# A change to a kernel

A Trainium2 kernel in raw Bass. Each change is traced through the code before it is run; then its result is given, and at the end why.

## The inputs

From the reference program:

~~~python
D_MODEL = 1024
BATCH = 1
SEQ = 1024
DEPTH = 2
DEC_BATCH = 1
DEC_SEQ = 32
PAST_LEN = 1024
CHUNK = 64
N_MEM = 256
NORM_EPS = 1e-6
NEG_INF = -1e30
N_EVEN = (DEPTH + 1) // 2
N_ODD = DEPTH // 2
GLA_HEADS = 4
GLA_DK = 64
GLA_DV = 128
GLA_QK = GLA_HEADS * GLA_DK
GLA_V = GLA_HEADS * GLA_DV
GLA_LR = 16
GLA_TAU = 16.0
SWA_HEADS = 8
SWA_KV_HEADS = 2
SWA_GROUP = SWA_HEADS // SWA_KV_HEADS
SWA_HD = 64
WINDOW = 128
WIN_CHUNKS = WINDOW // CHUNK
N_BUCKETS = 32
MAX_DIST = 128
AB_SIZES = (GLA_QK, GLA_QK, GLA_V, GLA_V, GLA_LR, SWA_HEADS * SWA_HD, SWA_KV_HEADS * SWA_HD, SWA_KV_HEADS * SWA_HD)
AB_SPLIT = tuple(int(s) for s in np.cumsum(AB_SIZES)[:-1])
AB_IN = int(sum(AB_SIZES))
AB_OUT = GLA_V + SWA_HEADS * SWA_HD
RW_HD = 64
RW_HEADS = D_MODEL // RW_HD
RW_DECAY_LORA = 64
RW_A_LORA = 64
RW_G_LORA = 128
RW_LN_EPS = 64e-5
X_HEADS = 4
X_HD = D_MODEL // X_HEADS
D_FF = ((8 * D_MODEL + 3 * 256 - 1) // (3 * 256)) * 256
f32 = jnp.float32
~~~

The reference program's inputs, by name, type and shape:

~~~text
x_prompt: float32 [1, 1024, 1024]
x_sample: float32 [1, 32, 1024]
cache_swa_k: float32 [1, 1, 128, 2, 64]
cache_swa_v: float32 [1, 1, 128, 2, 64]
state_gla: float32 [1, 1, 4, 64, 128]
state_rwkv: float32 [1, 1, 16, 64, 64]
state_shift: float32 [1, 1, 1024]
cache_mem_k: float32 [2, 1, 256, 4, 256]
cache_mem_v: float32 [2, 1, 256, 4, 256]
mem_prompt: float32 [1, 256, 1024]
rel_bias: float32 [32, 8]
norm_mix: float32 [2, 1024]
norm_xattn: float32 [2, 1024]
norm_ffn: float32 [2, 1024]
norm_mem: float32 [2, 1024]
norm_final: float32 [1024]
ab_w_in: float32 [1, 1024, 2320]
gla_w_a2: float32 [1, 16, 256]
gla_b_a: float32 [1, 256]
gla_onorm: float32 [1, 128]
swa_sink: float32 [1, 8]
ab_w_out: float32 [1, 1024, 1024]
rw_mu: float32 [1, 6, 1024]
rw_wr: float32 [1, 1024, 1024]
rw_wk: float32 [1, 1024, 1024]
rw_wv: float32 [1, 1024, 1024]
rw_wo: float32 [1, 1024, 1024]
rw_w0: float32 [1, 1024]
rw_w1: float32 [1, 1024, 64]
rw_w2: float32 [1, 64, 1024]
rw_a0: float32 [1, 1024]
rw_a1: float32 [1, 1024, 64]
rw_a2: float32 [1, 64, 1024]
rw_g1: float32 [1, 1024, 128]
rw_g2: float32 [1, 128, 1024]
rw_kk: float32 [1, 1024]
rw_ka: float32 [1, 1024]
rw_rk: float32 [1, 16, 64]
rw_lnx_w: float32 [1, 1024]
rw_lnx_b: float32 [1, 1024]
xa_wq: float32 [2, 1024, 1024]
xa_wk: float32 [2, 1024, 1024]
xa_wv: float32 [2, 1024, 1024]
xa_wo: float32 [2, 1024, 1024]
ffn_w1: float32 [2, 1024, 2816]
ffn_w3: float32 [2, 1024, 2816]
ffn_w2: float32 [2, 2816, 1024]
~~~

## The kernel

This version passes the check below. Parts that the changes do not touch are left out, as marked.

~~~python
from contextlib import ExitStack, contextmanager
import numpy as np
import concourse.bass as bass
from concourse import mybir
F32 = mybir.dt.float32
F32R = mybir.dt.float32r
ALU = mybir.AluOpType
ACT = mybir.ActivationFunctionType
AX = mybir.AxisListType
ds = bass.ds
P = 128
D = 1024
# ... lines 13 to 15 left out
TOK = SEQ + DEC
# ... lines 17 to 19 left out
NCH = TOK // C
# ... lines 21 to 24 left out
HD = 64
# ... lines 26 to 30 left out
PAIRS = RH // 2
# ... lines 32 to 54 left out
def three_passes(nc, outs, lhs, rhs, start, stop):
    (lh, ll), (rh, rl) = lhs, rhs
    for n, (l, r) in enumerate(((lh, rh), (lh, rl), (ll, rh))):
# ... lines 58 to 63 left out
def gla(nc, ps, a, o, ab, gate, y, x, ones, ident):
    PB = BLK // C
    with ExitStack() as ctx:
        sb = lambda s, *shape: ctx.enter_context(nc.sbuf_tensor(f"gl_{s}", [P, *shape], F32))
        sem = lambda s: ctx.enter_context(semaphore(nc, f"gl_{s}"))
# ... lines 69 to 72 left out
        mask, keep, gain, eps, one = sb("mask", P), sb("keep", BLK), sb("gain", 1), sb("eps", 1), sb("one", 1)
        sq, rsg = sb("sq", GLA_HEADS, BLK), sb("rs", GLA_HEADS, BLK)
        z_in, qk_in, v_in, g_in = ([sem(f"{s}_in{i}") for i in range(2)] for s in ("z", "qk", "v", "g"))
# ... lines 76 to 81 left out
        squares, sums, logs, scales, gated, normed, done, stored = (
            sem(s) for s in ("squares", "sums", "logs", "scales", "gated", "normed", "done", "stored"))
        A, G, S, Y, TOTAL = 0, 2, 3, 5, 7
        block = ctx.enter_context(nc.Block())
        two = lambda d, r, b: d[r:r + 2 * P, columns(b)].rearrange("(a p) t -> p a t", p=P)
        four = lambda r, b: ab[r:r + 4 * P, columns(b)].rearrange("(h p) t -> p h t", p=P)
        halves = (slice(0, HD), slice(HD, P))
        old, new = (lambda c: 2 if c == NPC else c % 2), (lambda c: 3 if c == NPC else (c + 1) % 2)
        by_chunk = lambda t: t.rearrange("r p (c t) -> r p c t", t=C)
        chunks = lambda b: slice(b * PB, (b + 1) * PB)
        @block.sync
        def _(sp):
# ... lines 94 to 108 left out
            def load_g(b):
                if b >= 2:
                    sp.wait_ge(done, b - 1)
                sp.dma_start(sg[:, b % 2], four(R_G, b)).then_inc(g_in[b % 2], 16)
            def store(n, src):
                dst = (o["p_gla"], o["s_gla"])[n][0, 0].rearrange("(p h) a b -> h a p b", h=2)
                for h, r in enumerate(halves):
                    sp.dma_start(dst[h], state[r, src]).then_inc(stored, 16)
# ... lines 117 to 121 left out
            for h, r in enumerate(halves):
# ... lines 123 to 135 left out
        def _(pool):
# ... lines 137 to 141 left out
            for b in range(BLOCKS):
# ... lines 143 to 152 left out
                for h, r in enumerate(halves):
# ... lines 154 to 159 left out
        def _(pe):
# ... lines 161 to 175 left out
            def scan(c):
# ... lines 177 to 180 left out
                for p, r in enumerate(halves):
# ... lines 182 to 217 left out
        def _(dve):
# ... lines 219 to 228 left out
            def queries(b):
# ... lines 230 to 234 left out
                for h, r in enumerate(halves):
# ... lines 236 to 263 left out
            for c in range(NCH):
# ... lines 265 to 278 left out
                if b and r == 9:
                    dve.wait_ge(normed, b)
                    dve.wait_ge(gated, b)
                    bend(b - 1, 0, GLA_HEADS).then_inc(done, 1)
            b = BLOCKS - 1
            dve.wait_ge(gated, BLOCKS)
# ... lines 285 to 290 left out
        def _(act):
# ... lines 292 to 324 left out
                nc.scalar.activation(sq[:, h0:h1], y[:, h0:h1, columns(b)], ACT.Square).then_inc(squares, 1)
            def log(b, h, bank):
                act.wait_ge(sums, GLA_HEADS * b + h + 1)
                if b:
                    act.wait_ge(normed, b)
                nc.scalar.activation(rsg[:, h], ps[:, bank, 0:BLK], ACT.Ln, bias=eps[:], scale=1.0 / P).then_inc(logs, 1)
            def scale(b, h0, h1):
                act.wait_ge(logs, GLA_HEADS * b + h1)
                nc.scalar.activation(rsg[:, h0:h1], rsg[:, h0:h1], ACT.Exp, scale=-0.5).then_inc(scales, 1)
            def silu(b):
                act.wait_ge(g_in[b % 2], 16 * (b // 2 + 1))
                nc.scalar.activation(sg[:, b % 2], sg[:, b % 2], ACT.Silu).then_inc(gated, 1)
            soft(0)
            grow(0)
            kv_(0)
            for c in range(NCH):
                if c + 1 < NCH:
                    kv_(c + 1)
                leave(c)
                b, r = c // PB, c % PB
                if b and r == 0:
                    square(b - 1, 0, GLA_HEADS)
                if b and 1 <= r <= GLA_HEADS:
                    log(b - 1, r - 1, TOTAL)
                if b + 1 < BLOCKS:
                    if r == 1:
                        soft(b + 1)
                    if r == 5:
                        grow(b + 1)
                if b and r == 6:
                    scale(b - 1, 0, GLA_HEADS)
                if b and r == 7:
                    silu(b - 1)
                if b == BLOCKS - 1 and r == 9:
                    silu(b)
                    nc.scalar.preload_act_table_set(LN_EXP)
            b = BLOCKS - 1
            square(b, 0, 1)
            square(b, 1, 2)
            for h in range(GLA_HEADS):
                log(b, h, h)
                scale(b, h, h + 1)
                if h + 2 < GLA_HEADS:
                    square(b, h + 2, h + 3)
def delta_scan(nc, ps, a, ra_d, g_d, kbt_d, vt_d, tt_d, dec, y, p_out, s_out, x, x_d, ln, ident):
    N, SLOTS = NPC + 1, 3
    with ExitStack() as ctx:
        sb = lambda s, *shape: ctx.enter_context(nc.sbuf_tensor(f"ds_{s}", [P, *shape], F32))
        sem = lambda s: ctx.enter_context(semaphore(nc, f"ds_{s}"))
# ... lines 374 to 392 stand in the diff
        two = lambda n: (0, 0) if n == 0 else (1 + (n - 1) // 2, (n - 1) % 2)
        last = lambda l: 2 * l
# ... lines 395 to 405 stand in the diff
        def _(sp):
            sp.dma_start(of_head[:], a["c_heads"][1]).then_inc(heads_in, 16)
            sp.dma_start(by_pair(turned[:, 0]), a["state_rwkv"][0, 0].rearrange("h i j -> i h j")).then_inc(init_in, 16)
            for l in range(LOADS):
                if l >= SLOTS:
                    sp.wait_ge(y_done, last(l - SLOTS) + 1)
                c, w = chunks(l)
                for t, d in ((g_in, g_d), (ra_in, ra_d)):
                    sp.dma_start(t[:, l % SLOTS, :, 0:w, :], d[:, :, c:c + w, :].rearrange("p r c x -> r p c x"))\
# ... lines 415 to 422 stand in the diff
                    sp.dma_start(v[h * HD:h * HD + C, l % SLOTS, :, 0:w, :],
                                 vt_d[:, h * C:(h + 1) * C, c:c + w, :].rearrange("p s c x -> s p c x"))\
                        .then_inc(rest_in[l % SLOTS], 16)
                if l == SLOTS:
                    sp.dma_start(x[:], x_d.rearrange("(k p) t -> p k t", p=P)).then_inc(x_in, 16)
                if 6 <= l < 14:
                    j, s, h = (l - 6) // 4, (l - 6) // 2 % 2, l % 2
                    sp.dma_start(ln[s * HD:(s + 1) * HD, j, h::2], (a["rw_lnx_w"][0], a["rw_lnx_b"][0])[j]
                                 .rearrange("(q s h d) -> s h d q", s=2, h=2, d=HD)[s, h]).then_inc(ln_in, 16)
            sp.wait_ge(end_out, 2)
            for n, dst in enumerate((p_out, s_out)):
                sp.dma_start(dst.rearrange("h i j -> i h j"), by_pair(turned[:, n])).then_inc(stored, 16)
            sp.wait_ge(stored, 32)
            sp.wait_ge(x_in, 16)
            sp.wait_ge(ln_in, 128)
        @block.gpsimd
        def _(pool):
            for l in range(LOADS):
                if l >= SLOTS:
                    pool.wait_ge(y_done, last(l - SLOTS) + 1)
                elif l:
                    clear(nc.gpsimd, l)
                if l < SLOTS:
                    pool.wait_ge(tt_cleared[l], 1)
                c, w = chunks(l)
                s, got = l % SLOTS, tt_in[l % SLOTS]
                for odd in range(2):
                    for h in range(2):
                        r = odd * HD + h * C
                        for sub in range(w):
                            pool.dma_start(tt[r:r + C, s, sub, :, h, C:HD], tt_d[odd, h, :, :, c + sub, :]).then_inc(got, 16)
        @block.tensor
        def _(pe):
            pe.wait_ge(init_in, 16)
            for p in range(PAIRS):
                mm = nc.tensor.transpose(ps[:, 7, p * HD:(p + 1) * HD], turned[:, 0, p, :], ident[0:HD, 0:HD])
            mm.then_inc(init_turned, 1)
            side = (slice(0, HD), slice(HD, P))
            def z_part(q, lhs, rhs, start):
                for p in range(4 * q, 4 * q + 4):
                    at = p // 2 % 2 * HD
                    mm = nc.tensor.matmul(ps[side[p % 2], q, at:at + HD], lhs(p).rearrange("r h t -> r (h t)"), rhs(p),
                                          start=start and p < 4 * q + 2, stop=not start, skip_group_check=True)
                return mm
            def y_part(n, lhs, rhs, start, pairs=range(PAIRS)):
                for p in pairs:
                    at = p // 2 * HD
                    mm = nc.tensor.matmul(ps[side[p % 2], 6 + n % 2, at:at + HD], lhs(p),
                                          rhs(p).rearrange("r h t -> r (h t)"), start=start and p < 2, stop=not start,
                                          skip_group_check=True)
                return mm
# ... lines 474 to 480 stand in the diff
                for q in range(2):
                    z_part(q, lambda p: g[:, s, p, 0], lambda p: v[:, l % SLOTS, p, sub, :], True)
                for q in range(2):
                    if n < 2:
                        pe.wait_ge(init_set, 2)
                    else:
                        pe.wait_ge(state_ready, 2 * (n - 1) + q + 1)
                    z_part(q, lambda p: ra[:, s, p, 0], lambda p: S[:, p, :], False).then_inc(z_done, 1)
                if n >= 2:
                    pe.wait_ge(y_out, n - 1)
                pe.wait_ge(tt_in[l % SLOTS], tt_due(l))
                for q in range(2):
                    if q == 0:
                        y_part(n, lambda p: S[:, p, :], lambda p: ra[:, s, p, 1], True, range(2))
                    pe.wait_ge(z_out, 2 * n + q + 1)
                    if n:
                        pe.wait_ge(s_added, 2 * (n - 1) + q + 1)
                    for p in range(4 * q, 4 * q + 4):
                        r, at = side[p % 2], p // 2 % 2 * HD
                        mm = nc.tensor.matmul(ps[:, 2 + 2 * q + p % 2, at:at + HD],
                                              tt[r, l % SLOTS, sub, p // 2].rearrange("r h t -> r (h t)"),
                                              z[r, p // 2, :], start=True, stop=True)
                    mm.then_inc(u_done, 1)
                y_part(n, lambda p: S[:, p, :], lambda p: ra[:, s, p, 1], True, range(2, PAIRS))
# ... lines 505 to 514 stand in the diff
            for n in range(2):
                for p in range(PAIRS):
                    mm = nc.tensor.transpose(ps[0:HD, 2 * n + p // 4, p % 4 * P:p % 4 * P + P], state[:, n, p, :], ident[:])
                mm.then_inc(end_turned, 1)
        @block.vector
        def _(dve):
            clear(nc.vector, 0)
            nc.vector.memset(state[:, 0], 0.0).then_inc(init_set, 1)
            dve.wait_ge(init_turned, 1)
            nc.vector.tensor_copy(state[:, 1], bank(7, PAIRS)).then_inc(init_set, 1)
            dve.wait_ge(init_set, 2)
            for n in range(N):
                l, sub = two(n)
                S = state[:, which(n)]
# ... lines 529 to 535 stand in the diff
                    u = ps[:, 2 + 2 * q:4 + 2 * q, 0:2 * HD].rearrange("p e (a i) -> p e a i", i=HD)
                    nc.vector.tensor_tensor(by_side(vu), u, by_side(v[:, l % SLOTS, :, sub, :]), ALU.add)\
                        .then_inc(u_out, 1)
                for q in range(2):
                    dve.wait_ge(s_done, 2 * n + q + 1)
                    nc.vector.tensor_tensor(half(S, q), bank(2 + 2 * q), half(S, q), ALU.add).then_inc(s_added, 1)
                    dve.wait_ge(s_added, 2 * n + q + 1)
                    decay = dec[:, 4 * q:4 * q + 4, chunk(n):chunk(n) + 1].broadcast_to([P, 4, HD])
                    nc.vector.tensor_tensor(half(S, q), half(S, q), decay, ALU.mult).then_inc(state_ready, 1)
            for n in range(2):
                dve.wait_ge(end_turned, n + 1)
                nc.vector.tensor_copy(turned[:, n].rearrange("i (q a) j -> i q (a j)", q=2), ps[0:HD, 2 * n:2 * n + 2, :])\
                    .then_inc(end_out, 1)
        @block.scalar
        def _(act):
            act.wait_ge(heads_in, 16)
            def open_out(n):
                l, sub = two(n)
                act.wait_ge(rows_in[l % SLOTS], 16 * ROWS * loads(l))
                if n >= 2:
                    act.wait_ge(y_done, n - 1)
                for t, src in ((g, g_in), (ra, ra_in)):
                    for h in range(2):
                        nc.scalar.activation(t[:, n % 2, :, :, h], src[:, l % SLOTS, :, sub, :]
                                             .rearrange("r p (a t) -> r p a t", a=2), ACT.Copy, scale=of_head[:, h:h + 1])\
                            .then_inc(opened, 1)
            def empty(n):
                act.wait_ge(y_done, n + 1)
                nc.scalar.activation(y[:, :, chunk(n) * C:(chunk(n) + 1) * C],
                                     ps[:, 6 + n % 2, 0:4 * HD].rearrange("p (a t) -> p a t", a=PAIRS), ACT.Copy)\
                    .then_inc(y_out, 1)
            open_out(0)
            for n in range(N):
                if n + 1 < N:
                    open_out(n + 1)
                empty(n)
def front(nc, ps, a, o, x, h, rs, ident, ones):
    W, MT = 2 * P, NM // P
    with ExitStack() as ctx:
        sb = lambda s, *shape: ctx.enter_context(nc.sbuf_tensor(f"fr_{s}", [P, *shape], F32))
        half = lambda s, *shape: ctx.enter_context(nc.sbuf_tensor(f"fr_{s}", [P, *shape], F32R))
        sem = lambda s: ctx.enter_context(semaphore(nc, f"fr_{s}"))
        t, w, out = sb("t", 2, D), sb("w", 2, KT, W), sb("out", 2, MT, W)
        wh, wl = half("wh", 2, KT, W), half("wl", 2, KT, W)
        mh, ml = half("mh", 2, KT, NM), half("ml", 2, KT, NM)
        m = x[:, :, SEQ - NM:SEQ]
        acc, sq, g, eps, col = sb("acc", TOK), sb("sq", 2, BLK), sb("g", 3, KT), sb("eps", 1), sb("col", 2 * MT)
        ident_in, ones_set, eps_set, gain_in = sem("ident_in"), sem("ones_set"), sem("eps_set"), sem("gain_in")
        tile_in, w_in, stored = ([sem(f"{n}{s}") for s in range(2)] for n in ("tile_in", "w_in", "stored"))
# ... lines 585 to 602 left out
        def _(sp):
            def load_tile(j):
                tok, src, _, _ = tiles[j]
                if j >= 2:
                    sp.wait_ge(turned, 2 * (j - 1))
                sp.dma_start(t[0:tok, j % 2], src).then_inc(tile_in[j % 2], 16)
            def load(u):
                if u >= 2:
                    sp.wait_ge(lows, u - 1)
                _, src, _, c0 = units[u]
                sp.dma_start(w[:, u % 2], src[:, c0:c0 + W].rearrange("(k p) n -> p k n", p=P)).then_inc(w_in[u % 2], 16)
# ... lines 614 to 621 left out
            for i, v in enumerate((a["norm_mem"][0], a["norm_mem"][1], a["norm_mix"][0])):
# ... lines 623 to 646 left out
        def _(pe):
            def turn(j):
                tok = tiles[j][0]
                pe.wait_ge(tile_in[j % 2], 16 * (j // 2 + 1))
# ... lines 651 to 668 left out
            for u, (l, *_) in enumerate(units):
# ... lines 670 to 781 left out
class Weights:
    def __init__(self, nc, ctx, name, units, groups, side):
        self.nc, self.units, self.groups = nc, units, groups
        self.wt = ctx.enter_context(nc.sbuf_tensor(f"{name}_w", [P, 2, KT, P], F32, side=side))
        self.wh = ctx.enter_context(nc.sbuf_tensor(f"{name}_wh", [P, 2, KT, P], F32R, side=side))
        self.wl = ctx.enter_context(nc.sbuf_tensor(f"{name}_wl", [P, 2, KT, P], F32R, side=side))
        self.landed = [ctx.enter_context(semaphore(nc, f"{name}_landed{s}")) for s in range(2)]
        self.highs = ctx.enter_context(semaphore(nc, f"{name}_highs"))
        self.lows = ctx.enter_context(semaphore(nc, f"{name}_lows"))
        self.due, seen = [], [0, 0]
        for j, (load, kt) in enumerate(units):
            seen[j % 2] += 16 * len(load(self.wt[:, j % 2, 0:kt]))
            self.due.append(seen[j % 2])
    def load(self, sp, j):
        if j < len(self.units):
# ... lines 797 to 799 left out
            for dst, src in load(self.wt[:, j % 2, 0:kt]):
                sp.dma_start(dst, src).then_inc(self.landed[j % 2], 16)
# ... lines 802 to 815 left out
def columns(b):
    return slice(b * BLK, (b + 1) * BLK)
class Groups:
    def __init__(self, nc, ctx, name, ps, units, width=BLK, ring=2 * BLOCKS, side="left"):
        self.nc, self.ps, self.width, self.ring = nc, ps, width, ring
        self.done = ctx.enter_context(semaphore(nc, f"{name}_groups"))
        self.emptied = [ctx.enter_context(semaphore(nc, f"{name}_emptied{i}")) for i in range(ring)]
        self.weights = Weights(nc, ctx, name, units, self.done, side)
# ... lines 824 to 830 left out
        at, before = self.place(j, b)
# ... lines 832 to 841 left out
    def sum_across(self, pe, j, rhs, ready):
# ... lines 843 to 848 left out
        for k in range(KT):
            pe.wait_ge(ready, k + 1)
            for n, (weight, part) in enumerate(((w.wh, rhs[0]), (w.wh, rhs[1]), (w.wl, rhs[0]))):
# ... lines 852 to 859 left out
        at, before = self.place(j, b)
# ... lines 861 to 866 left out
        sb = lambda s, *shape: ctx.enter_context(nc.sbuf_tensor(f"{name}_{s}", [P, *shape], F32))
        sem = lambda s: ctx.enter_context(semaphore(nc, f"{name}_{s}"))
# ... lines 869 to 907 left out
class Norm(Rms):
    def __init__(self, nc, ctx, name, x, parts, gain, rs, ones, acc=None, sq=None):
# ... lines 910 to 912 left out
        self.gain_in, self.highs, self.lows = (ctx.enter_context(semaphore(nc, f"{name}_{s}"))
# ... lines 914 to 936 left out
def after_mixer(nc, ps, a, o, x, l, ys, mix, wo, rs, ident, ones, ahead=(), ending=None):
# ... lines 938 to 942 left out
    first = [FF + 2 * f0 + KT * p for p, (f0, _) in enumerate(parts)]
    with ExitStack() as ctx:
        with nc.sbuf_tensor(f"xq{l}", [P, KT, TOK], F32, side="right") as q, \
                nc.sbuf_tensor(f"xmem{l}", [P, 2, 2, mt * D], F32, side="right") as mem:
            pass
        y2 = ctx.enter_context(nc.sbuf_tensor(f"am{l}_y", [P, 2, KT, TOK], F32R, side="right"))
# ... lines 949 to 957 left out
        groups = Groups(nc, ctx, f"am{l}", ps, units, ring=4, side="right")
# ... lines 959 to 972 left out
        after = Rms(nc, ctx, f"am{l}_after", x, rs, ones, norm.acc, norm.sq)
        gate = norm.sq
        sem = lambda s: ctx.enter_context(semaphore(nc, f"am{l}_{s}"))
        y_highs, y_lows, silus, gated, highs, lows, ahead_in = (
            sem(s) for s in ("y_highs", "y_lows", "silus", "gated", "act_highs", "act_lows", "ahead_in"))
# ... lines 978 to 985 left out
        keys, vals = [by_row(mem[:, w, 0]) for w in range(2)], [by_row(mem[:, w, 1]) for w in range(2)]
# ... lines 987 to 993 left out
        def _(sp):
# ... lines 995 to 999 left out
            for j in range(2, len(units)):
# ... lines 1001 to 1007 left out
                if j == FF:
                    for dst, src in ahead:
                        sp.dma_start(dst, src).then_inc(ahead_in, 16)
# ... lines 1011 to 1013 left out
        def _(pe):
            def turn_keys(w):
# ... lines 1016 to 1020 left out
                for k in range(KT):
                    for t in range(mt):
                        mm = nc.tensor.transpose(ps[:, 4 + k // 2, (k % 2 * mt + t) * P:(k % 2 * mt + t + 1) * P],
                                                 keys[w][:, t, k * P:(k + 1) * P], ident[:])
# ... lines 1025 to 1097 left out
            for p, (f0, n) in enumerate(parts):
# ... lines 1099 to 1113 left out
        def _(act):
# ... lines 1115 to 1169 left out
            for p, (f0, n) in enumerate(parts):
# ... lines 1171 to 1195 left out
        def _(dve):
# ... lines 1197 to 1219 left out
            def leave(n):
# ... lines 1221 to 1223 left out
                tiles, at = slice(2 * h, 2 * h + 2), slice(t0, t0 + m)
# ... lines 1225 to 1279 left out
            for p, (f0, n) in enumerate(parts):
                for i in range(n):
# ... lines 1282 to 1289 left out
                    for b in range(BLOCKS):
                        groups.wait_summed(dve, j + 1, b)
                        dve.wait_ge(gated, BLOCKS * f + b + 1)
# ... lines 1293 to 1303 left out
        def _(pool):
# ... lines 1305 to 1310 left out
            for f in range(nf):
                for b in range(BLOCKS):
                    pool.wait_ge(silus, BLOCKS * f + b + 1)
                    nc.gpsimd.tensor_tensor(silu[:, columns(b)], silu[:, columns(b)], rs[:, columns(b)], ALU.mult)\
                        .then_inc(gated, 1)
# ... lines 1316 to 1326 left out
def low_ranks(nc, ps, a, o, x, rs, x_d, cols, weights, parts, into, mix_d, pairones):
# ... lines 1328 to 1331 left out
    with ExitStack() as ctx:
        sb = lambda s, *shape: ctx.enter_context(nc.sbuf_tensor(f"lr_{s}", [P, *shape], F32))
        sem = lambda s: ctx.enter_context(semaphore(nc, f"lr_{s}"))
# ... lines 1335 to 1339 left out
        SLOTS = 5
# ... lines 1341 to 1353 left out
        count, before = [0] * SLOTS, []
        for n, (dst, u, b) in enumerate(tiles):
            before.append(count[n % SLOTS])
            count[n % SLOTS] += 32 if b == BLOCKS - 1 else 16
        def scale(ops, w, back, name, lo, hi):
            by = (un if back == 0 else mu)[:, MU[name]].rearrange("p (k o) -> p k o", o=1).broadcast_to([P, KT, hi - lo])
            return ops.tensor_tensor(w[:, back, :, lo:hi], w[:, 1, :, lo:hi], by, ALU.mult)
# ... lines 1361 to 1363 left out
        def _(sp):
# ... lines 1365 to 1380 left out
            for n, (dst, u, b) in enumerate(tiles):
# ... lines 1382 to 1395 left out
        def _(pe):
# ... lines 1397 to 1409 left out
            def look_wa(b):
# ... lines 1411 to 1413 left out
                for half in range(2):
                    r = slice(HD * half, HD * half + HD)
# ... lines 1416 to 1440 left out
        def _(act):
# ... lines 1442 to 1462 left out
            def bend(n, mid, rows_, func):
                act.wait_ge(lowered, n + 1)
                b, r = n % BLOCKS, slice(*rows_)
# ... lines 1466 to 1514 left out
        def _(dve):
# ... lines 1516 to 1536 left out
            def rest(n):
                b, k = n // KT % BLOCKS, n % KT
                dve.wait_ge(highs, n + 1)
                cols = slice(b * BLK, b * BLK + wide(b))
# ... lines 1541 to 1561 left out
        def _(pool):
# ... lines 1563 to 1565 left out
            for n, (w, there, name, lo, hi) in enumerate(((wa, 2, "w", 0, HD), (wg, 1, "g", 0, P))):
# ... lines 1567 to 1581 left out
def tables(nc, ps, a, x, rs, groups, parts, w_d, a_d, r_d, mix_d, beta_d, ra_d, g_d, kbt_d, vt_d, lt_d, tt_d, bonus_d, dec, ident,
# ... lines 1583 to 1586 left out
    with ExitStack() as ctx:
        sb = lambda s, *shape: ctx.enter_context(nc.sbuf_tensor(f"tb_{s}", [P, *shape], F32))
        sem = lambda s: ctx.enter_context(semaphore(nc, f"tb_{s}"))
# ... lines 1590 to 1597 left out
        ra, kb, gs, kbt = rk[:, 0], rk[:, 1], gk[:, 0], gk[:, 1]
# ... lines 1599 to 1602 left out
        inv_m = [flat(t, q).rearrange("l (a s t) -> l a s t", a=per[q], s=C)
                 for q, t in enumerate((kk3, gk[:].rearrange("p a c x -> p (a c) x")))]
        eyes = [flat(t, q) for q, t in enumerate((ckr, rk[:].rearrange("p a c x -> p (a c) x")))]
        rows_x = [t.rearrange("l (s x) -> l s x", s=C) for t in eyes]
        inv_x = [t.rearrange("l s (a t) -> l a s t", a=per[q]) for q, t in enumerate(rows_x)]
# ... lines 1608 to 1650 left out
        def tile_low(eng, ops, n):
            b, k = n // KT % BLOCKS, n % KT
            eng.wait_ge(part_highs, n + 1)
            at = slice(b * BLK, b * BLK + wide(b))
            ops.tensor_tensor(parts[1][:, k, at], ms[:, n % RING, 0:wide(b)], whole(parts[0][:, k, at]), ALU.subtract)\
                .then_inc(part_lows[b], 1)
        def store_v(sp, p):
            sp.wait_ge(bonus_done, p + 1)
            sp.dma_start(pair_rows(bonus_d, p), extra).then_inc(bonus_out, 16)
# ... lines 1660 to 1697 left out
        def substitute(eng, ops, n, q, i):
# ... lines 1699 to 1708 left out
            ops.tensor_tensor(t, inv_x[q][:, lo:hi, r0:r1, i:i + 1].broadcast_to([lanes[q], m, r, w]),
# ... lines 1710 to 1713 left out
            ops.tensor_tensor(block_, block_, t, ALU.add).then_inc(added[n], 1)
        @block.sync
        def _(sp):
# ... lines 1717 to 1720 left out
            for j, v in enumerate((a["rw_kk"][0], a["rw_ka"][0], a["rw_rk"][0].rearrange("h d -> (h d)"))):
# ... lines 1722 to 1740 left out
            for s in range(STEPS):
# ... lines 1742 to 1745 left out
                if crosses(s):
                    sp.wait_ge(kbt_out, len(PIECES) * (p + 1))
                    sp.dma_start(kbt_d[p], kbt[:]).then_inc(kbt_stored, 16)
                    sp.wait_ge(g_out, len(PIECES) * (p + 1))
                    sp.dma_start(g_d[p], gs[:]).then_inc(g_stored, 16)
# ... lines 1751 to 1793 left out
        def _(pe):
# ... lines 1795 to 1807 left out
            def cross(p, i):
# ... lines 1809 to 1814 left out
                for k in range(c0, c1):
                    for r in (slice(0, HD), slice(HD, P)):
# ... lines 1817 to 1824 left out
                for k in range(c0, c1):
                    for r in (slice(0, HD), slice(HD, P)):
# ... lines 1827 to 1829 left out
            def turn(p):
                for b in range(BLOCKS):
                    groups.wait_emptied(pe, 2 * KT + p, b)
                for i in range(3):
# ... lines 1834 to 1837 left out
                    for k in range(6 * i, min(6 * i + 6, 17)):
                        n = HD if k < 16 else C
                        for h in range(2):
                            r = slice(h * HD, (h + 1) * HD)
# ... lines 1842 to 1873 left out
        def _(act):
# ... lines 1875 to 1942 left out
            def put_kbt(p, i):
# ... lines 1944 to 1947 left out
                nc.scalar.activation(kbt[:, c0:c1, :], ps[:, 6, 0:(c1 - c0) * HD].rearrange("p (c j) -> p c j", j=HD),
# ... lines 1949 to 2108 left out
                    scaled_rows(q)
                if u >= 1:
                    bonus(u - 1)
                if u >= 0:
                    steps(*((0, 0), (0, 3), (3, 11), (11, 18), (18, 27), (27, 37), (37, 45), (45, 52))[u])
            bonus(PAIRS - 1)
            steps(52, 2 * (C - 1) - top)
        @block.gpsimd
        def _(pool):
            nc.gpsimd.memset(lift[:], 0.5 * float(np.log(NORM_SCALE))).then_inc(lift_set, 1)
            nc.gpsimd.memset(e[:, :, 0:1], 1.0).then_inc(ones_set, 1)
            pool.wait_ge(consts_in, 16 * 8)
            nc.gpsimd.tensor_scalar(cols[:, 3], cols[:, 1], -1.0, 1.0, ALU.mult, ALU.add).then_inc(cols_set, 1)
            def mix_tile(n):
                i, b, k = n // (BLOCKS * KT), n // KT % BLOCKS, n % KT
                if n >= RING:
                    m = n - RING
                    pool.wait_ge(part_lows[m // KT % BLOCKS], m // (BLOCKS * KT) * KT + m % KT + 1)
                pool.dma_start(ms[:, n % RING, 0:wide(b)], mix_d[i][k * P:(k + 1) * P, b * BLK:b * BLK + wide(b)])\
                    .then_inc(ms_in[n % RING], 16)
            for n in range(BLOCKS * KT + RING):
                mix_tile(n)
            for s in range(1, PAIRS + 1):
                q = s - 1
                for b in range(BLOCKS):
                    groups.wait_emptied(pool, KT + q, b)
                pool.wait_ge(rated, q + 1)
                if q:
                    pool.wait_ge(t_done, q)
                nc.gpsimd.tensor_tensor(kn, K[:, q % 2], rate, ALU.mult).then_inc(kn_done, 1)
                pool.wait_ge(kkn_done, q + 1)
                pool.wait_ge(kn_done, q + 1)
                nc.gpsimd.tensor_tensor(rate, kkn, A[:, q % 2], ALU.mult).then_inc(b_done, 1)
                if s == V0 - 1:
                    for n in range(BLOCKS * KT + RING, 2 * BLOCKS * KT):
                        if n - RING >= (BLOCKS + 1) * KT and n - RING < (BLOCKS + 2) * KT:
                            tile_low(pool, nc.gpsimd, n - RING)
                        mix_tile(n)
                    for n in range(2 * BLOCKS * KT - RING, (BLOCKS + 2) * KT):
                        tile_low(pool, nc.gpsimd, n)
            set_eyes(pool, 0)
            for n in range(2 * (C - 1)):
                if n == 10:
                    set_eyes(pool, 1)
                substitute(pool, nc.gpsimd, 1, n // (C - 1), n % (C - 1))
def delta_post(nc, ps, a, y, bonus_d, g_d, pairones, ident, cols, weights, parts):
    with ExitStack() as ctx:
        sb = lambda s, *shape: ctx.enter_context(nc.sbuf_tensor(f"do_{s}", [P, *shape], F32))
        sem = lambda s: ctx.enter_context(semaphore(nc, f"do_{s}"))
# ... lines 2158 to 2164 stand in the diff
        new_centred, new_squares, new_sums, new_logs, new_scales, new_done = (
            sem(f"new_{s}") for s in ("centred", "squares", "sums", "logs", "scales", "done"))
        block = ctx.enter_context(nc.Block())
        n, HALF, UNITS = PAIRS, SEQ // 2, 2 * PAIRS
        at = lambda u: slice(u % 2 * HALF, (u % 2 + 1) * HALF)
        new = y[:, :, SEQ:TOK]
        by_pair = lambda t: t.rearrange("p (k t) -> p k t", k=PAIRS)
# ... lines 2172 to 2184 stand in the diff
                    for j, src in enumerate((bonus_d, g_d)):
                        heads = src[:, SEQ:TOK].rearrange("(q s e d) t -> s e d q t", s=2, e=2, d=HD)
                        for s in range(2):
                            for e in range(2):
                                sp.dma_start(new_in[s * HD:(s + 1) * HD, j, e::2], heads[s, e]).then_inc(new_landed, 16)
        @block.gpsimd
        def _(pool):
# ... lines 2192 to 2198 stand in the diff
        def _(pe):
            pe.wait_ge(centre_set, 1)
            nc.tensor.matmul(ps[:, 6, 0:PAIRS * DEC], centre[:], new, start=True, stop=True).then_inc(new_centred, 1)
            def centre_unit(u):
                if u >= 4:
                    pe.wait_ge(scaled, u - 3)
                nc.tensor.matmul(ps[:, u % 4, :], centre[:], y[:, u // 2, at(u)], start=True, stop=True).then_inc(centred, 1)
            centre_unit(0)
            centre_unit(1)
            pe.wait_ge(new_squares, 1)
            nc.tensor.matmul(ps[:, 7, 0:PAIRS * DEC], pairones[:], new_sq[:], start=True, stop=True).then_inc(new_sums, 1)
            for u in range(UNITS):
                pe.wait_ge(squares, u + 1)
                if u >= 2:
                    pe.wait_ge(logs, u - 1)
                nc.tensor.matmul(ps[:, 4 + u % 2, :], pairones[:], sq[:, u % 4], start=True, stop=True).then_inc(sums, 1)
                if u + 2 < UNITS:
                    centre_unit(u + 2)
        @block.scalar
        def _(act):
            nc.scalar.preload_act_table_set(LN_EXP)
            act.wait_ge(eps_set, 1)
            def square(u):
                act.wait_ge(centred, u + 1)
                if u >= 4:
                    act.wait_ge(sums, u - 3)
                nc.scalar.activation(sq[:, u % 4], ps[:, u % 4, :], ACT.Square).then_inc(squares, 1)
            def high(p):
                if p == 0:
                    act.wait_ge(new_done, 5)
                act.wait_ge(gated, 2 * (p + 1))
                nc.scalar.activation(parts[0][:, p], y[:, p], ACT.Copy).then_inc(highs, 1)
            act.wait_ge(new_centred, 1)
            nc.scalar.activation(new_sq[:], ps[:, 6, 0:PAIRS * DEC], ACT.Square).then_inc(new_squares, 1)
            square(0)
            act.wait_ge(new_sums, 1)
            nc.scalar.activation(new_rs[:], ps[:, 7, 0:PAIRS * DEC], ACT.Ln, bias=eps[:], scale=1.0 / HD).then_inc(new_logs, 1)
            act.wait_ge(new_logs, 1)
            nc.scalar.activation(new_rs[:], new_rs[:], ACT.Exp, scale=-0.5).then_inc(new_scales, 1)
            for u in range(UNITS):
                p = u // 2
                if u + 1 < UNITS:
                    square(u + 1)
                act.wait_ge(sums, u + 1)
                if u >= 4:
                    act.wait_ge(scaled, u - 3)
                nc.scalar.activation(rs[:, u % 4], ps[:, 4 + u % 2, :], ACT.Ln, bias=eps[:], scale=1.0 / HD).then_inc(logs, 1)
                act.wait_ge(logs, u + 1)
                nc.scalar.activation(rs[:, u % 4], rs[:, u % 4], ACT.Exp, scale=-0.5).then_inc(scales, 1)
                if u % 2 and p < 2:
                    weights.high(act, p)
                if u % 2 and p >= 2:
                    high(p - 2)
            high(n - 2)
            high(n - 1)
        @block.vector
        def _(dve):
            def low(p):
                dve.wait_ge(highs, p + 1)
                nc.vector.tensor_tensor(parts[1][:, p], y[:, p], whole(parts[0][:, p]), ALU.subtract).then_inc(lows, 1)
            def sample():
                gain, shift = (cols[:, j].rearrange("p (k o) -> p k o", o=1).broadcast_to([P, PAIRS, DEC]) for j in range(2))
                dve.wait_ge(new_scales, 1)
                nc.vector.tensor_tensor(new, by_pair(ps[:, 6, 0:PAIRS * DEC]), by_pair(new_rs[:]), ALU.mult).then_inc(new_done, 1)
                dve.wait_ge(new_done, 1)
                nc.vector.tensor_tensor(new, new, gain, ALU.mult).then_inc(new_done, 1)
                dve.wait_ge(new_done, 2)
                nc.vector.tensor_tensor(new, new, shift, ALU.add).then_inc(new_done, 1)
            def sample_end():
                dve.wait_ge(new_done, 3)
                dve.wait_ge(new_landed, 128)
                nc.vector.tensor_tensor(new, new, new_in[:, 0], ALU.add).then_inc(new_done, 1)
                dve.wait_ge(new_done, 4)
                nc.vector.tensor_tensor(new, new, new_in[:, 1], ALU.mult).then_inc(new_done, 1)
            nc.vector.scalar_tensor_tensor(out=centre[:], in0=pairones[:], scalar=-1.0 / HD, in1=ident[:], op0=ALU.mult,
                                           op1=ALU.add).then_inc(centre_set, 1)
            sample()
            for u in range(UNITS):
                p = u // 2
                dve.wait_ge(scales, u + 1)
# ... lines 2279 to 2285 stand in the diff
                    weights.low(dve, p)
                if u == 3:
                    sample_end()
                if u % 2 and p >= 3:
                    low(p - 3)
            for p in range(n - 3, n):
                low(p)
def odd_layer(nc, ps, a, o, x, rs, ident, ones, cols):
    dram = lambda name, *shape: nc.dram_tensor(f"rw_{name}_d", shape, F32, kind="Internal").ap()
    rT, wT, aT, gT, bonus_d, x_d = (dram(s, D, TOK) for s in ("r", "w", "a", "g", "bonus", "x"))
    mix_d, beta_d = dram("mix", 2, D, TP), dram("beta", RH, TOK)
    ra, g_d, kbt_d = (dram(s, PAIRS, P, NCH, HD) for s in ("ra", "gg", "kbt"))
    vt_d = dram("vt", PAIRS, HD, NCH, HD)
    lt_d, tt_d = (dram("lt0", 2, 5, NCH, C, C), dram("lt1", 2, 3, PADDED, C, C)), dram("tt", 2, 2, C, PAIRS // 2, PADDED, C)
    with ExitStack() as mix:
        dec = mix.enter_context(nc.sbuf_tensor("rw_dec", [P, PAIRS, NCH], F32))
        pairones = mix.enter_context(nc.sbuf_tensor("pairones", [P, P], F32))
        with nc.cleanup_on_exit(), ExitStack() as ctx:
            parts2 = ctx.enter_context(nc.sbuf_tensor("rw_parts", [P, 2, KT, TP], F32R))
            parts = (parts2[:, 0], parts2[:, 1])
            units = [(lambda dst, u=u, w=a[f"rw_w{n}"][0]: plain(w)(u, dst), KT) for n in "rkv" for u in range(KT)]
            groups = Groups(nc, ctx, "rw", ps, units, LAST, BLOCKS)
            with nc.cleanup_on_exit():
                low_ranks(nc, ps, a, o, x, rs, x_d, cols, groups.weights, parts, (wT, aT, gT), mix_d, pairones)
            with nc.cleanup_on_exit():
                tables(nc, ps, a, x, rs, groups, parts, wT, aT, rT, mix_d, beta_d, ra, g_d, kbt_d, vt_d, lt_d, tt_d, bonus_d, dec,
                       ident, pairones)
        y = mix.enter_context(nc.sbuf_tensor("rw_y", [P, KT, TOK], F32))
        ln = mix.enter_context(nc.sbuf_tensor("rw_ln", [P, 2, PAIRS], F32))
        with nc.cleanup_on_exit():
            delta_scan(nc, ps, a, ra, g_d, kbt_d, vt_d, tt_d, dec, y, o["p_rwkv"][0, 0], o["s_rwkv"][0, 0], x, x_d, ln, ident)
        wo = a["rw_wo"][0]
        def load_out(u, dst):
            half = wo[:, u * P:(u + 1) * P].rearrange("(q s h d) n -> s h d q n", s=2, h=2, d=HD)
            return [(dst[s * HD:(s + 1) * HD, h::2, :], half[s, h])
                    for s in range(2) for h in range(2)]
        def ending(weights, parts):
            with nc.cleanup_on_exit():
                delta_post(nc, ps, a, y, bonus_d, gT, pairones, ident, ln, weights, parts)
        after_mixer(nc, ps, a, o, x, 1, None, mix, load_out, rs, ident, ones, ending=ending)
def finish(nc, ps, a, o, x, rs, ident):
    pieces = [(i * P, P, o["y_prompt"][0, i * P:(i + 1) * P, :]) for i in range(SEQ // P)]
    pieces.append((SEQ, DEC, o["y_sample"][0]))
    with nc.cleanup_on_exit(), ExitStack() as ctx:
        g = ctx.enter_context(nc.sbuf_tensor("fin_g", [P, KT], F32))
        h = ctx.enter_context(nc.sbuf_tensor("fin_h", [P, 2, KT, P], F32))
        t = ctx.enter_context(nc.sbuf_tensor("fin_t", [P, 4, D], F32))
        gain_in, normed, turned, copied = (ctx.enter_context(semaphore(nc, f"fin_{s}")) for s in
                                           ("gain_in", "normed", "turned", "copied"))
        stored = [ctx.enter_context(semaphore(nc, f"fin_stored{s}")) for s in range(4)]
        block = ctx.enter_context(nc.Block())
        @block.sync
        def _(sp):
            sp.dma_start(g[:], a["norm_final"].rearrange("(t p) -> p t", p=P)).then_inc(gain_in, 16)
            for i, (c0, tok, dst) in enumerate(pieces):
# ... lines 2341 to 2345 left out
        def _(dve):
            dve.wait_ge(gain_in, 16)
            for i, (c0, tok, dst) in enumerate(pieces):
# ... lines 2349 to 2357 left out
        def _(pe):
            for i, (c0, tok, dst) in enumerate(pieces):
# ... lines 2360 to 2368 left out
        def _(act):
            for i, (c0, tok, dst) in enumerate(pieces):
# ... lines 2371 to 2376 left out
def odd_columns(a, cols):
    of = [a["rw_mu"][0, i] for i in range(6)] + [a["norm_mix"][1], a["rw_w0"][0], a["rw_a0"][0]]
    return [(cols[:, i], v.rearrange("(t p) -> p t", p=P)) for i, v in enumerate(of)]
def even_products(nc, ps, a, o, h, rs, ab, gate, y, ident):
# ... lines 2381 to 2392 left out
    with ExitStack() as ctx:
        sb = lambda s, *shape: ctx.enter_context(nc.sbuf_tensor(f"sw_{s}", [P, *shape], F32))
        sem = lambda s: ctx.enter_context(semaphore(nc, f"sw_{s}"))
# ... lines 2396 to 2409 left out
        table_in, looked, row_set, table_out, spread, varied, sink_in, gate_in = (
            sem(s) for s in ("table_in", "looked", "row_set", "table_out", "spread", "varied", "sink_in", "gate_in"))
# ... lines 2412 to 2420 left out
        halves = (slice(0, HD), slice(HD, P))
        at = lambda c: EXT_CACHE if c == N - 1 else c * CHUNK
# ... lines 2423 to 2428 left out
        def _(sp):
# ... lines 2430 to 2436 left out
            sp.dma_start(b[:], a["gla_w_a2"][0]).then_inc(gate_in, 16)
            sp.dma_start(bcol[:], a["gla_b_a"][0].rearrange("(t p) -> p t", p=P)).then_inc(gate_in, 16)
# ... lines 2439 to 2472 left out
        def _(pe):
# ... lines 2474 to 2486 left out
            def gate_tile(n):
                u, blk = n // BLOCKS, n % BLOCKS
                pe.wait_ge(gate_in, 32)
# ... lines 2490 to 2525 left out
            def meets(c):
# ... lines 2527 to 2532 left out
                for k, r in enumerate(halves):
                    nc.tensor.matmul(ps[r, 7, 2 * P:4 * P], vt[:, c % 2, r], both[:, k], start=True, stop=False)
                for k, r in enumerate(halves):
# ... lines 2536 to 2558 left out
        def _(dve):
            weights.low(dve, 0)
            weights.low(dve, 1)
            def keys(j, blk):
# ... lines 2563 to 2571 left out
            def bend(dst, j, blk, rows_=slice(0, P)):
# ... lines 2573 to 2629 left out
            for j in range(GLA0):
                if j:
                    weights.low(dve, j + 1)
                for blk in range(BLOCKS):
                    if j < 2:
                        keys(j, blk)
                    elif j < 6:
                        bend(q[:, j - 2, columns(blk)], j, blk)
                    else:
                        bend(low[:, columns(blk)], j, blk, slice(0, GLA_LR))
# ... lines 2640 to 2662 left out
        def _(act):
# ... lines 2664 to 2668 left out
            def gate_tile(n):
                u, blk = n // BLOCKS, n % BLOCKS
                act.wait_ge(gates, n + 1)
                if n == 0:
                    act.wait_ge(gate_in, 32)
# ... lines 2674 to 2702 left out
def even_layer(nc, ps, a, o, x, rs, ident, ones, ab, gate, cols):
    with ExitStack() as mix:
        with ExitStack() as at_right:
            h2 = at_right.enter_context(nc.sbuf_tensor("h0", [P, 2, KT, TOK], F32R, side="right"))
# ... lines 2707 to 2736 left out
        ps = top.enter_context(nc.psum_tensor("ps", [P, 8, 512], F32))
# ... lines 2738 to 2790 left out
~~~

## The check

Each version is built for the chip and then run in the instruction-level simulator with its race detector on. The run must end, and the outputs must be finite and agree with the reference within bounds. A version can fail by a data race, a semaphore race, a deadlock, NaN or inf, wrong values, a read of memory that it has not written, or a refusal by the build. The simulator fills memory that was never written with NaN and refuses most reads of bytes that still belong to an earlier tile. The race detector takes semaphore waits and drains, with what follows from them, as order. Queue order serves between TensorE's matmuls and transposes, except in the row-tile case below; on another engine it does not order a compute instruction's write after an earlier compute instruction's read, whatever the distance. It also counts as data races, when nothing orders them, two engines on one PSUM bank and 32-partition quadrant, reads included; two matmuls from different row tiles of one tiling mode into one bank and quadrant; and two Pool instructions in which different Q7 cores both read or both write the same 16 partitions, the cores being counted from each operand's start partition. A wait on an engine's compute instruction covers its earlier compute instructions. Most reads of SBUF or PSUM bytes last written under another tensor's name are refused, padding included.

## Change 1, to the kernel above

~~~diff
--- before.py
+++ after.py
@@ -374,19 +374,20 @@
         state = sb("state", 2, PAIRS, HD)
         turned = ctx.enter_context(nc.sbuf_tensor("ds_turned", [HD, 2, PAIRS, P], F32))
         of_head = sb("of_head", 2)
-        g_in, ra_in, kbt, v = (sb(s, SLOTS, PAIRS, 2, HD) for s in ("g_in", "ra_in", "kbt", "v"))
+        g_in, ra_in, v = (sb(s, SLOTS, PAIRS, 2, HD) for s in ("g_in", "ra_in", "v"))
+        kbt = sb("kbt", SLOTS, PAIRS, 2, 2, HD)
         tt = sb("tt", SLOTS, 2, PAIRS // 2, 2, HD)
         g, ra = (sb(s, 2, PAIRS, 2, 2, C) for s in ("g", "ra"))
         z, vu = sb("z", PAIRS // 2, HD), sb("vu", PAIRS, HD)
         heads_in, init_in, init_turned, init_set = sem("heads_in"), sem("init_in"), sem("init_turned"), sem("init_set")
-        tt_cleared, v_cleared = ([sem(f"{t}_cleared{s}") for s in range(SLOTS)] for t in ("tt", "v"))
+        tt_cleared, v_cleared, keys_cleared = ([sem(f"{t}_cleared{s}") for s in range(SLOTS)] for t in ("tt", "v", "keys"))
         opened = sem("opened")
         rows_in, rest_in, tt_in = ([sem(f"{t}{s}") for s in range(SLOTS)] for t in ("rows_in", "rest_in", "tt_in"))
         z_done, z_out, u_done, u_out = sem("z_done"), sem("z_out"), sem("u_done"), sem("u_out")
         s_done, s_added, state_ready, y_done, y_out = (
             sem(s) for s in ("s_done", "s_added", "state_ready", "y_done", "y_out"))
         end_turned, end_out, stored, x_in, ln_in = (sem(s) for s in ("end_turned", "end_out", "stored", "x_in", "ln_in"))
-        ROWS, REST, OPENS = 2, 3, 4
+        ROWS, OPENS = 2, 4
         block = ctx.enter_context(nc.Block())
         chunk = lambda n: NPC if n == 0 else n - 1
         which = lambda n: 1 if n == 0 else 0
@@ -395,11 +396,14 @@
         chunks = lambda l: (2 * (l - 1), 2) if l else (NPC, 1)
         LOADS = NPC // 2 + 1
         loads = lambda l: l // SLOTS + 1
+        rest_due = lambda l: 16 * (6 * loads(l) - (2 if l % SLOTS == 0 else 0))
         tt_due = lambda l: 16 * (8 * loads(l) - (4 if l % SLOTS == 0 else 0))
         half = lambda t, q: t[:, 4 * q:4 * q + 4, :]
         bank = lambda b, w=4: ps[:, b, 0:w * HD].rearrange("p (a i) -> p a i", i=HD)
         by_pair = lambda t: t.rearrange("i p (h j) -> i (p h) j", h=2)
         def clear(ops, at):
+            for h in range(2):
+                ops.memset(kbt[h * HD:(h + 1) * HD, at, :, :, 1 - h], 0.0).then_inc(keys_cleared[at], 1)
             ops.memset(tt[:, at], 0.0).then_inc(tt_cleared[at], 1)
             ops.memset(v[:, at], 0.0).then_inc(v_cleared[at], 1)
         @block.sync
@@ -415,8 +419,13 @@
                         .then_inc(rows_in[l % SLOTS], 16)
                 if l >= SLOTS:
                     sp.wait_ge(y_done, last(l - SLOTS) + 2)
-                sp.dma_start(kbt[:, l % SLOTS, :, 0:w, :], kbt_d[:, :, c:c + w, :].rearrange("p r c x -> r p c x"))\
-                    .then_inc(rest_in[l % SLOTS], 16)
+                if l < SLOTS:
+                    sp.wait_ge(keys_cleared[l], 2)
+                for h in range(2):
+                    r = slice(h * HD, (h + 1) * HD)
+                    for sub in range(w):
+                        sp.dma_start(kbt[r, l % SLOTS, :, sub, h, :], kbt_d[:, r, c + sub, :].rearrange("p r x -> r p x"))\
+                            .then_inc(rest_in[l % SLOTS], 16)
                 if l < SLOTS:
                     sp.wait_ge(v_cleared[l], 1)
                 for h in range(2):
@@ -474,7 +483,7 @@
             for n in range(N):
                 (l, sub), s = two(n), n % 2
                 S = state[:, which(n)]
-                pe.wait_ge(rest_in[l % SLOTS], 16 * REST * loads(l))
+                pe.wait_ge(rest_in[l % SLOTS], rest_due(l))
                 pe.wait_ge(opened, OPENS * (n + 1))
                 if n:
                     pe.wait_ge(z_out, 2 * n)
@@ -505,10 +514,9 @@
                 for q in range(2):
                     pe.wait_ge(u_out, 2 * n + q + 1)
                     for p in range(4 * q, 4 * q + 4):
-                        for h in range(2):
-                            r, at = side[h], p % 4 * HD
-                            mm = nc.tensor.matmul(ps[r, 2 + 2 * q, at:at + HD], kbt[r, l % SLOTS, p, sub, :], vu[r, p, :],
-                                                  start=True, stop=True)
+                        at = p % 4 * HD
+                        mm = nc.tensor.matmul(ps[:, 2 + 2 * q, at:at + HD], kbt[:, l % SLOTS, p, sub].rearrange("r h j -> r (h j)"), vu[:, p, :],
+                                              start=True, stop=True)
                     mm.then_inc(s_done, 1)
                 y_part(n, lambda p: vu[:, p, :], lambda p: g[:, s, p, 1], False).then_inc(y_done, 1)
             pe.wait_ge(state_ready, 2 * N)
@@ -529,7 +537,7 @@
                 for q in range(2):
                     dve.wait_ge(z_done, 2 * n + q + 1)
                     nc.vector.tensor_copy(z[:, 2 * q:2 * q + 2, :], bank(q, 2)).then_inc(z_out, 1)
-                dve.wait_ge(rest_in[l % SLOTS], 16 * REST * loads(l))
+                dve.wait_ge(rest_in[l % SLOTS], rest_due(l))
                 for q in range(2):
                     dve.wait_ge(u_done, 2 * n + q + 1)
                     by_side = lambda t: half(t, q).rearrange("r (a e) i -> r e a i", e=2)
@@ -2158,7 +2166,8 @@
         inp, sq, rs, eps = sb("in", 2, 2, SEQ), sb("sq", 4, SEQ // 2), sb("rs", 4, SEQ // 2), sb("eps", 1)
         new_in, new_sq, new_rs = sb("new_in", 2, PAIRS, DEC), sb("new_sq", PAIRS * DEC), sb("new_rs", PAIRS * DEC)
         centre = sb("centre", P)
-        tile_in, new_landed = [sem("in0"), sem("in1")], sem("new_landed")
+        bonus_in, gate_in = ([sem(f"{t}{s}") for s in range(2)] for t in ("bonus_in", "gate_in"))
+        new_landed = sem("new_landed")
         eps_set, centre_set, centred, squares, sums, logs, scales, scaled, shifted, gated, highs, lows = (
             sem(s) for s in ("eps_set", "centre_set", "centred", "squares", "sums", "logs", "scales", "scaled", "shifted",
                              "gated", "highs", "lows"))
@@ -2172,13 +2181,13 @@
         @block.sync
         def _(sp):
             for p in range(n):
-                if p >= 2:
-                    sp.wait_ge(gated, 2 * (p - 1))
-                for j, src in enumerate((bonus_d, g_d)):
+                for j, (src, got, free) in enumerate(((bonus_d, bonus_in, shifted), (g_d, gate_in, gated))):
+                    if p >= 2:
+                        sp.wait_ge(free, 2 * (p - 1))
                     for s in range(2):
                         head = p // 2 * 4 + 2 * s + p % 2
                         sp.dma_start(inp[s * HD:(s + 1) * HD, p % 2, j], src[head * HD:(head + 1) * HD, 0:SEQ])\
-                            .then_inc(tile_in[p % 2], 16)
+                            .then_inc(got[p % 2], 16)
                 if p < 2:
                     weights.load(sp, p)
                 if p == 1:
@@ -2192,7 +2201,7 @@
             nc.gpsimd.memset(eps[:], RW_LN_EPS).then_inc(eps_set, 1)
             for u in range(UNITS):
                 p = u // 2
-                pool.wait_ge(tile_in[p % 2], 64 * (p // 2 + 1))
+                pool.wait_ge(gate_in[p % 2], 32 * (p // 2 + 1))
                 pool.wait_ge(shifted, u + 1)
                 nc.gpsimd.tensor_tensor(y[:, p, at(u)], y[:, p, at(u)], inp[:, p % 2, 1, at(u)], ALU.mult).then_inc(gated, 1)
         @block.tensor
@@ -2279,7 +2288,7 @@
                 nc.vector.scalar_tensor_tensor(out=y[:, p, at(u)], in0=ps[:, u % 4, :], scalar=cols[:, 0, p:p + 1],
                                                in1=rs[:, u % 4], op0=ALU.mult, op1=ALU.mult).then_inc(scaled, 1)
                 dve.wait_ge(scaled, u + 1)
-                dve.wait_ge(tile_in[p % 2], 64 * (p // 2 + 1))
+                dve.wait_ge(bonus_in[p % 2], 32 * (p // 2 + 1))
                 nc.vector.scalar_tensor_tensor(out=y[:, p, at(u)], in0=y[:, p, at(u)], scalar=cols[:, 1, p:p + 1],
                                                in1=inp[:, p % 2, 0, at(u)], op0=ALU.add, op1=ALU.add).then_inc(shifted, 1)
                 if u % 2 and p < 2:
~~~

### Trace

1. Hunks in order.
- `delta_scan` buffers: `kbt` grows from `[P,3,8,2,64]` to `[P,3,8,2,2,64]` (slot, pair, sub, h, j); new semaphores `keys_cleared[0..2]`; `REST` removed.
- `rest_due(l)` added; `clear` gains two memsets of `kbt[h*64:(h+1)*64, at, :, :, 1-h]`.
- SP: waits `keys_cleared[l] >= 2` for l<3; one `kbt` DMA becomes `2*w` DMAs into `kbt[r, slot, :, sub, h, :]`.
- PE waits `rest_due(l)`.
- State matmuls: two 64-row tiles become one matmul over 128 rows into `ps[:, 2+2q, at:at+64]`.
- DVE waits `rest_due(l)`.
- `delta_post`: `tile_in` splits into `bonus_in`, `gate_in`; SP waits `shifted` or `gated`; Pool and DVE wait `32*(p//2+1)`.

2. Sizes. PAIRS=8, HD=64, SLOTS=3. `g` holds 2·2·C per pair and `lhs(p)` gives 64 output partitions from "(h t)", so C=32, NCH=33, NPC=32, N=33, LOADS=17. `kbt` per partition: 3·8·2·2·64·4 = 24576 bytes, up from 12288. The rest of `delta_scan`: `state` 4096, `turned` 8192, `g_in`, `ra_in`, `v` 12288 each, `tt` 12288, `g`, `ra` 8192 each, `z` 1024, `vu` 2048, `of_head` 8. With `kbt` that is 105480. Outer tensors `y` and `x` are 8·1056·4 = 33792 each, `dec` 1056, `pairones` 512, `ln` 64. Sum 174696; `rs`, `ident`, `ones`, `cols` are allocated in lines left out. The printed total stands over 35 KiB below about 208 KiB.

3. Does `rest_due` match the increments? Load 0 has w=1: 2 `kbt` DMAs plus 2 `v` DMAs = 64; `rest_due(0)=16*(6-2)=64`. Loads 1, 2 (w=2): 4+2=6 DMAs = 96; `rest_due(1)=16*6=96`. Load 3 in slot 0: 64+96=160; `16*(12-2)=160`. Load 15: slot 0, loads=6, 64+5·96=544=16·34. Load 16: slot 1, loads=6, 576=16·36. Every value is the full count of its slot.

4. Can load l+3's increments fill the wait for load l? They follow `sp.wait_ge(y_done, last(l - SLOTS) + 2)`. For load 3: the printed lines use `last(0)+1` and `+2`; the definition printed is `last = lambda l: 2 * l`, so y_done ≥ 2, steps 0 and 1 done. Load 0 serves only n=0. For load 4: last(1)=2, y_done ≥ 4; load 1 serves n=1, 2, finished at y_done 3. PE waits on `rest_in` at the start of each step, before its y_done. DVE waits on `rest_in` before `u_out`, which PE waits on before the final `y_part`. Both waits on load l therefore precede the later increments.

5. Overwrite of `kbt` after PE reads. The state matmuls of step n precede `y_part(...).then_inc(y_done, 1)` on PE, and that wait covers earlier PE instructions. Load 16 needs last(13)+2=28; load 13 serves n=25, 26, done at 27. The wait sits above the new DMAs, so the reads are finished.

6. Who writes every byte read? The matmul reads `kbt[:, slot, p, sub]`, all 128 partitions × (h, j). Memsets write rows 0–63 at h=1 and rows 64–127 at h=0, both subs. DMAs write rows 0–63 at h=0, rows 64–127 at h=1 for sub<w. Step 0 reads slot 0, sub 0 only, which load 0 writes. Sub 1 of slot 0 is first read at n=6 (`two(6)=(3,1)`), after load 3 with w=2. The zero blocks are never rewritten. All bytes are under the name `ds_kbt`.

7. Order memset to PE read. `clear(nc.vector, 0)` runs on DVE, `clear(nc.gpsimd, l)` for l=1, 2 on Pool. SP waits `keys_cleared[l] >= 2`, both increments, then issues DMAs whose completion PE awaits on `rest_in`. The chain memset → SP wait → DMA → `rest_in` → PE orders it. No deadlock: Pool's `clear(1)` follows only `tt_cleared[0]` from DVE; DVE's `clear` comes first on its queue.

8. Pool neighbours: do different Q7 cores write the same 16 partitions? Cores are counted from each operand's start partition. For slot 1, memset h=0 covers partitions 0–63 with cores 0–3; memset h=1 starts at 64, so cores 0–3 write partitions 64–127. Those two share no partitions. The next instruction is `ops.memset(tt[:, at], 0.0)`, starting at partition 0: cores 4–7 write partitions 64–127. So partitions 64–79 are written by core 0 in the second `kbt` memset and by core 4 in the `tt` memset. The check counts two Pool instructions in which different cores both write the same 16 partitions, with no condition on shared bytes. Between them in `clear` there is only `.then_inc(keys_cleared[at], 1)`; Pool never waits on `keys_cleared`. The Trainium skill, GPSIMD Engine Reference, states that consecutive Pool instructions are no barrier between the Q7 cores. Pool's first wait afterwards, `tt_cleared[l] >= 1`, comes after the `v` memset. The `v[:, at]` memset clashes the same way. In the earlier code both memsets started at partition 0, with one core mapping. The pair is unordered on every schedule, at l=1 and again l=2: a data race.

9. Merged matmul values. lhsT is [128, (h j)=128], block diagonal; output row h·64+j = sum over rows of half h of `kbt[r,h,j]·vu[r,p,i]`, the same as before. `vu[:, p, :]` is written on all 128 partitions by the DVE add. Strides (h: 64, j: 1) merge. `start=True, stop=True` on each matmul, disjoint columns at 0, 64, 128, 192 in banks 2 and 4; clearing bits leaves data. Bank 2+2q was written by row-tiled u matmuls, and `u_out ≥ 2n+q+1` follows `u_done`, so they are complete. The result is unchanged.

10. DMA shapes: destination `kbt[r, slot, :, sub, h, :]` is [64, 8, 64]; source `kbt_d[:, r, c+sub, :]` rearranged is [64, 8, 64], last dimension contiguous. c+sub peaks at 32 < 33.

11. `delta_post`. Each semaphore gets two DMAs per p: 32, matching `32*(p//2+1)`; p=7 waits 128. Bonus reload for p=2 waits `shifted ≥ 2`, the DVE reads of u=0, 1 of `inp[:,0,0]`, which follow DVE's waits on `bonus_in[0]`. Gate reload waits `gated ≥ 2`, Pool's reads. p=7 waits 12, units of p=5. `shifted` for p needs bonus p but not gate p, and every load that it needs is issued earlier, so there is no cycle.

12. Weighing. Counts, coverage, values and `delta_post` close. The single fault is step 8: the Pool memset of `kbt[64:128, ...]` followed without a wait by `memset(tt[:, at])`, different cores on partitions 64–127. It holds on every schedule and is met early in `delta_scan`. The version should fail with a data race.

Verdict before the run: it fails with a data race (chance of passing: 10 in 100).

### Result

The version failed with a data race.

~~~text
RaceCondition: Serialization hazard (Pool instruction with Q7 core 0 writing SBUF partitions 64-79 then Pool instruction with Q7 core 4 writing SBUF partitions 64-79): the earlier instruction is Pool instruction #447 and engine Pool is only synchronized with Pool instructions through #441 when the current instruction issues; two Q7 cores both reading, or both writing, the same 16 SBUF partitions at the same time can corrupt data and hang the Pool engine (seen on trn2 hardware). Make the Pool engine wait for the earlier instruction's completion before it issues the current one.
Earlier instruction:
I-23204 :  PL Memset out=[dt.float32@ds_kbt_set+395264:[[6144, 64], [128, 16], [1, 64]]] mode=Const constant=0  update:S[ds_keys_cleared1]++1
Current instruction:
I-23205 :  PL Memset out=[dt.float32@ds_tt_set+1024:[[3072, 128], [1, 1024]]] mode=Const constant=0  update:S[ds_tt_cleared1]++1
~~~

## Trying a fix

Step 8 already found this fault. Instruction #447, I-23204, is its slot 1 `kbt` memset of the upper 64 partitions (core 0); I-23205 is the `ds_tt` memset (core 4). They meet on partitions 64-79, with Pool synchronized only through #441.

~~~diff
--- before.py
+++ after.py
@@ -403,6 +403,5 @@
         by_pair = lambda t: t.rearrange("i p (h j) -> i (p h) j", h=2)
         def clear(ops, at):
-            for h in range(2):
-                ops.memset(kbt[h * HD:(h + 1) * HD, at, :, :, 1 - h], 0.0).then_inc(keys_cleared[at], 1)
+            ops.memset(kbt[:, at], 0.0).then_inc(keys_cleared[at], 1)
             ops.memset(tt[:, at], 0.0).then_inc(tt_cleared[at], 1)
             ops.memset(v[:, at], 0.0).then_inc(v_cleared[at], 1)
@@ -421,5 +420,5 @@
                     sp.wait_ge(y_done, last(l - SLOTS) + 2)
                 if l < SLOTS:
-                    sp.wait_ge(keys_cleared[l], 2)
+                    sp.wait_ge(keys_cleared[l], 1)
                 for h in range(2):
                     r = slice(h * HD, (h + 1) * HD)
~~~

One memset of the whole slot starts at partition 0, so every memset in `clear` gives each Q7 core the same partitions, also between `v` of slot 1 and `kbt` of slot 2. It now covers the blocks that the DMAs fill, but SP still waits for `keys_cleared`, whose full count becomes 1. No space is added. The remaining risk is a second fault in the merged matmul or in `delta_post` that the first one hid; the trace's counts for both hold. Chance of passing: 90 in 100.

The patched version passed the check.

The run confirms that with one whole-slot memset of `kbt` and a wait for 1 the reported pair no longer clashes, and that no second fault shows; the patched version was not run on a chip. The patch cures the fault and gives up the half-slot clear: blocks that the DMAs fill are zeroed first. Pool waits on completion between memsets with differing cores, that of `v` before the next `kbt` included, would be another repair.

## Why change 1 failed

The deciding rule comes from the check and the message: two Pool instructions in which different Q7 cores write the same 16 partitions need a wait or an explicit drain between them, whether or not they share bytes. Before the change both memsets in `clear` started at partition 0, so each core kept its own partitions, and that protected these lines.

This kernel was not run on a chip. The message says that corruption and hangs were seen on trn2.

The trace in hindsight. Step 8 decided it and named the reported pair. Step 2 rested on allocations left out (`rs`, `ident`, `ones`, `cols`) and on C=32 and PAIRS=8 inferred from shapes; the message's row of 6144 elements for `kbt` fits PAIRS=8 and does not involve C, and the build accepted the space. Step 8 also named clashes with the `v[:, at]` memset and at l=2; the failing run stopped before them, and the patched version lacks them, since its three memsets in `clear` start at partition 0. Its pass with the other hunks unchanged supports steps 3 to 5 and 9 to 11 in the simulator, though no run tested those hunks alone.

To carry over. When a change adds or moves a GpSimd compute instruction, or changes the partition at which one of its operands starts, count the Q7 cores from each operand's start partition, also against Pool instructions on other tensors. Look for a wait or an explicit drain between any two in which different cores both read or both write the same 16 partitions.
